# A change to a kernel

A Trainium2 kernel in Tile. Each change is traced through the code before it is run; then its result is given, and at the end why.

## The inputs

From the reference program:

~~~python
D_MODEL = 1024
BATCH = 1
SEQ = 512
DEPTH = 1
CHUNK = 64
CONV_W = 4
EPS = 1e-6
DN_HEADS = 4
DN_DK = 128
DN_DV = 128
DN_QK = DN_HEADS * DN_DK
DN_V = DN_HEADS * DN_DV
DN_CONV_CH = 2 * DN_QK + DN_V
ML_HEADS = 4
ML_DK = 64
ML_DV = 128
ML_QK = ML_HEADS * ML_DK
ML_V = ML_HEADS * ML_DV
D_MIX = DN_V + ML_V
OFF_DN_QKV = 0
OFF_DN_Z = OFF_DN_QKV + DN_CONV_CH
OFF_DN_B = OFF_DN_Z + DN_V
OFF_DN_A = OFF_DN_B + DN_HEADS
OFF_ML_QK = OFF_DN_A + DN_HEADS
OFF_ML_V = OFF_ML_QK + 2 * ML_QK
OFF_ML_O = OFF_ML_V + ML_V
OFF_ML_I = OFF_ML_O + ML_V
OFF_ML_F = OFF_ML_I + ML_HEADS
D_IN = OFF_ML_F + ML_HEADS
N_EXPERTS = 32
TOP_K = 4
D_FF = D_MODEL
SWIGLU_LIMIT = 7.0
SWIGLU_ALPHA = 1.702
MOE_BLOCK = 256
kernel_name = 'hymba_gdn_mlstm_moe_adaln_block'
~~~

The reference program's inputs, by name, type and shape:

~~~text
x: float32 [1, 512, 1024]
c: float32 [1, 1024]
w_ada: float32 [1, 1024, 6144]
b_ada: float32 [1, 6144]
norm_mix: float32 [1, 1024]
w_in: float32 [1, 1024, 3600]
dn_conv: float32 [1, 4, 1536]
dn_a_log: float32 [1, 4]
dn_dt_bias: float32 [1, 4]
dn_norm: float32 [1, 128]
ml_conv: float32 [1, 4, 512]
ml_i_bias: float32 [1, 4]
ml_f_bias: float32 [1, 4]
ml_norm: float32 [1, 512]
w_out: float32 [1, 1024, 1024]
norm_ffn: float32 [1, 1024]
w_router: float32 [1, 1024, 32]
b_router: float32 [1, 32]
w_gate_up: float32 [1, 32, 1024, 2048]
b_gate_up: float32 [1, 32, 2048]
w_down: float32 [1, 32, 1024, 1024]
b_down: float32 [1, 32, 1024]
w_ada_final: float32 [1024, 2048]
b_ada_final: float32 [2048]
norm_final: float32 [1024]
~~~

## The kernel

This version passes the check below. Parts that the changes do not touch are left out, as marked.

~~~python
import math
from contextlib import ExitStack
import concourse.bass as bass
import concourse.tile as tile
from concourse import mybir
F32 = mybir.dt.float32
F32R = mybir.dt.float32r
I32 = mybir.dt.int32
AF = mybir.ActivationFunctionType
ALU = mybir.AluOpType
ET = mybir.EngineType
AX = mybir.AxisListType
PSUM = bass.MemoryType.PSUM
DRAM = bass.MemoryType.DRAM
BIG = 1e30
EPS = 1e-6
# ... lines 17 to 26 stand in the diff
    return bass.AP(tensor=ap.tensor, offset=ap.offset + off, ap=pat)
def chain(*its):
    for i in its:
        yield from i
class Base:
    def __init__(s, ctx, tc, I, out):
        s.ctx, s.tc, s.nc, s.I, s.out = ctx, tc, tc.nc, I, out
# ... lines 34 to 44 left out
        s.reserve = 0
    def pause(s, n):
        for _ in range(n):
# ... lines 48 to 50 left out
    def slot(s, shape, dt=F32, name="slot"):
        s.live += 1
        assert s.live <= NSLOT, (name, s.live)
        s.note("+")
        return s.big.tile(shape, dt, name=name, tag="slot")
    def free(s, n=1):
        s.live -= n
        s.note("-")
    def t2(s, shape, dt=F32, name="t2"):
        return s.wk.tile(shape, dt, name=name, tag="t2")
# ... lines 61 to 64 left out
    def sm(s, shape, dt=F32, name="sm"):
        return s.smp.tile(shape, dt, name=name, tag="s%d" % (4 * math.prod(shape[1:])))
# ... lines 67 to 74 left out
    def fill(s, room=0):
        while s.live < NSLOT - room - s.reserve and s.pending and (s.ordered or s.pending[0][0][0] not in ("gu", "wd") or s.pending[0][0][1] == 0):
            s._load()
# ... lines 78 to 86 left out
    def get(s, key):
        while key not in s.ready:
            s.note("g")
            s._load()
        return s.ready.pop(key)
    def rsqrt(s, y, x, n):
        v = s.nc.vector
        ti = s.sm([128, n], I32, name="rsi")
        hs = s.sm([128, n], name="rsh")
        t = s.sm([128, n], name="rst")
        v.tensor_scalar(ti, x.bitcast(I32), 1, None, op0=ALU.logical_shift_right)
        v.tensor_scalar(y.bitcast(I32), ti, -1.0, 1597463007.0, op0=ALU.mult, op1=ALU.add)
        v.tensor_scalar(hs, x, -0.5, None, op0=ALU.mult)
        for _ in range(3):
            if n == 1:
                v.scalar_tensor_tensor(t, y, hs, y, op0=ALU.mult, op1=ALU.mult)
            else:
                v.tensor_mul(t, y, y)
                v.tensor_mul(t, t, hs)
            v.scalar_tensor_tensor(y, t, 1.5, y, op0=ALU.add, op1=ALU.mult)
    def setup(s):
        nc, tc, I, ctx = s.nc, s.tc, s.I, s.ctx
        s.cst = ctx.enter_context(tc.tile_pool(name="cst", bufs=1))
        s.fcx = ExitStack()
        s.smp = ctx.enter_context(tc.tile_pool(name="smp", bufs=7))
        s.big = ctx.enter_context(tc.tile_pool(name="big", bufs=NSLOT))
        s.drp = ctx.enter_context(tc.tile_pool(name="drp", bufs=1, space=DRAM))
        s.wk = s.fcx.enter_context(tc.tile_pool(name="wk", bufs=WK))
        s.fc = s.fcx.enter_context(tc.tile_pool(name="fc", bufs=1))
# ... lines 116 to 132 left out
        g.iota(jp, pattern=[[1, 128]], base=0, channel_multiplier=-1)
        pc = c.tile([128, 1], I32, name="pc")
        g.iota(pc, pattern=[[0, 1]], base=0, channel_multiplier=1)
        q4 = s.sm([128, 4], I32, name="q4")
        g.iota(q4, pattern=[[-32, 4]], base=0, channel_multiplier=1)
        b8 = c.tile([128, 8], I32, name="b8")
        g.iota(b8, pattern=[[-16, 8]], base=0, channel_multiplier=1)
        f16 = s.t2([128, 4, 16], I32, name="f16")
        g.iota(f16, pattern=[[1, 4], [0, 16]], base=0, channel_multiplier=0)
        io = s.cst.tile([128, 128], F32, name="io")
        g.iota(io, pattern=[[1, 128]], base=0, channel_multiplier=0, allow_small_or_imprecise_dtypes=True)
        s.io = io
# ... lines 145 to 160 left out
        small.append((s.dnw, dram(I["dn_norm"], 0, [[0, 128], [1, 128]])))
        s.mlw = c.tile([128, 512], F32, name="mlw")
        small.append((s.mlw, dram(I["ml_norm"], 0, [[0, 128], [1, 512]])))
        s.wr = c.tile([128, 8, 32], F32, name="wr")
        s.br = c.tile([1, 32], F32, name="br")
        small.append((s.wr, dram(I["w_router"], 0, [[32, 128], [128 * 32, 8], [1, 32]])))
        small.append((s.br, I["b_router"]))
        s.small = small
        s.pump()
        def cmp(shape, src, val, op, name, dt=F32, op1=None, v1=None, eng=v):
            t = (s.cst if name in ("ident", "Us") else c).tile(shape, dt, name=name)
# ... lines 172 to 174 left out
        s.ident = cmp([128, 128], jp, 0.0, ALU.is_equal, "ident")
        s.U = cmp([128, 128], jp, 0.0, ALU.is_ge, "U")
        s.Us = cmp([128, 128], jp, 0.0, ALU.is_gt, "Us")
        s.M1 = cmp([128, 128], jp, 0.0, ALU.is_lt, "M1", op1=ALU.mult, v1=BIG)
        s.M2 = cmp([128, 128], jp, 0.0, ALU.is_ge, "M2", op1=ALU.mult, v1=BIG)
        qb = s.sm([128, 4], name="bmt")
        v.tensor_scalar(qb, q4, 0.0, None, op0=ALU.is_ge)
        qc = s.sm([128, 4], name="bmt")
        v.tensor_scalar(qc, q4, 32.0, None, op0=ALU.is_lt)
        v.tensor_mul(qb, qb, qc)
        t = c.tile([128, 1], I32, name="pm")
        v.tensor_scalar(t, pc, 31, None, op0=ALU.bitwise_and)
        pmf = s.cst.tile([128, 1], F32, name="pmf")
        v.tensor_copy(pmf, t)
        s.pmf = pmf
# ... lines 190 to 196 stand in the diff
            n = len(range(lo, hi, st))
            g.iota(s.rp[:, lo:hi:st], pattern=[[d, n]], base=o, channel_multiplier=0, allow_small_or_imprecise_dtypes=True)
        s.tokc = s.cst.tile([128, 4], F32, name="tokc")
        g.iota(s.tokc, pattern=[[-128, 4]], base=4096, channel_multiplier=-1, allow_small_or_imprecise_dtypes=True)
        tq = s.sm([128, 1], I32, name="tq")
        v.tensor_scalar(tq, pc, 5, None, op0=ALU.logical_shift_right)
        s.qoff = s.cst.tile([128, 1], F32, name="qoff")
        v.tensor_copy(s.qoff, tq)
        v.tensor_scalar(s.qoff, s.qoff, 512.0, 4096.0, op0=ALU.mult, op1=ALU.add)
        tb = s.t2([8, 128], I32, name="tb")
        g.iota(tb, pattern=[[1, 4], [0, 32]], base=4, channel_multiplier=-1)
        v.tensor_scalar(tb, tb, 3, None, op0=ALU.bitwise_and)
        s.B8 = s.cst.tile([8, 128], F32R, name="B8")
        v.tensor_scalar(s.B8, tb, 0.0, None, op0=ALU.is_equal)
        s.SELg = cmp([128, 16], io[:, 0:16], pmf, ALU.is_equal, "SELg")
        t = c.tile([128, 1], I32, name="pb")
# ... lines 213 to 215 left out
        s.off16 = cmp([128, 4, 16], f16, pbf, ALU.is_equal, "off16", op1=ALU.mult, v1=-1.0)
        v.tensor_scalar(s.off16, s.off16, 1.0, None, op0=ALU.add)
        s.blk = c.tile([128, 8], F32, name="blk")
        v.tensor_scalar(s.blk, b8, 0.0, None, op0=ALU.is_ge)
# ... lines 220 to 224 left out
        s.one = s.cst.tile([128, 128], F32, name="one")
# ... lines 226 to 247 left out
        s.yd = s.drp.tile([ROWA[32], 1024], F32, name="yd")
        s.bgD = s.drp.tile([8, 32, 512], F32, name="bgD")
# ... lines 250 to 266 left out
        v, sc = nc.vector, nc.scalar
# ... lines 268 to 278 left out
    def ada_mm(s, gi, kk):
# ... lines 280 to 287 left out
        if kk == 7:
# ... lines 289 to 298 left out
            if gi:
                s.R[gi] = s.drp.tile([128, 512], F32, name=f"Rd{gi}")
                nc.gpsimd.dma_start(s.R[gi], t)
    def head(s):
        nc = s.nc
        v, sc, te = nc.vector, nc.scalar, nc.tensor
        ss = s.fc.tile([128, 4], F32, name="ssx")
        rs = s.fc.tile([128, 4], F32, name="rsx")
# ... lines 307 to 330 left out
        W, P = [s.unit_prep(UNITS[0], (v, nc.gpsimd))], []
# ... lines 332 to 365 left out
        W[0] = None
# ... lines 367 to 370 left out
        W[1] = None
# ... lines 372 to 380 left out
        v, sc, te = nc.vector, nc.scalar, nc.tensor
# ... lines 382 to 400 left out
        for kk in (2 * q, 2 * q + 1):
# ... lines 402 to 409 left out
        v, te = nc.vector, nc.tensor
        gps = s.b1([128, 512], name="gps")
        for kk in (0, 2, 4, 6, 1, 3, 5, 7):
# ... lines 413 to 427 left out
        v, sc = nc.vector, nc.scalar
# ... lines 429 to 442 left out
        sc.activation(e, e, AF.Exp, scale=-1.0)
# ... lines 444 to 459 left out
        nc.tensor.matmul(p, s.U, s.gl, start=True, stop=True)
# ... lines 461 to 469 left out
    def split(s, w, parts, engs=None):
# ... lines 471 to 477 left out
    def unit_prep(s, u, engs=None):
        return s.split(s.get(("win", u)), (slice(0, 4), slice(4, 8)), engs)
    def background(s):
        nc = s.nc
        te = nc.tensor
        adaq = [(g, k) for g in (1, 2, 3) for k in range(8)]
        W = {}
        W[2], W[3] = s.W0, s.W1
# ... lines 486 to 534 left out
        for _ in range(n):
            next(s.bg, None)
            s.pump()
    def late(s, name, shape):
# ... lines 539 to 545 left out
        v, sc = nc.vector, nc.scalar
# ... lines 547 to 557 left out
        sc.activation(a, p, AF.Copy, scale=w[3])
# ... lines 559 to 581 left out
        v, sc = nc.vector, nc.scalar
# ... lines 583 to 590 left out
        sc.activation(th, p, AF.Tanh, scale=0.5)
# ... lines 592 to 601 left out
UNITS = ["k0", "k1", "v0", "v1", "q0", "q1", "mq0", "mk0", "mv0", "mv1", "z0", "z1", "o0", "o1"]
# ... lines 603 to 605 left out
class Mixer(Base):
    def rownorm(s, kind, out, scale):
        yield from s.pause(2 if kind == "q" else 1)
        nc = s.nc
        v, sc, te = nc.vector, nc.scalar, nc.tensor
# ... lines 611 to 617 left out
        ss = s.t2([128, 512], name="ssr")
# ... lines 619 to 641 left out
    def dn_A(s, b):
        nc = s.nc
        v, sc, te = nc.vector, nc.scalar, nc.tensor
# ... lines 645 to 651 left out
        E = s.t2([128, 4, 128], name="E")
# ... lines 653 to 656 left out
        sc.activation(E, E, AF.Exp, scale=-1.0)
# ... lines 658 to 668 left out
    def dn_inv16(s):
# ... lines 670 to 678 left out
        W, W2 = s.t2([128, 2, 16, 16], name="inv"), s.t2([128, 2, 16, 16], name="inv")
# ... lines 680 to 709 left out
    def dn_inv(s, g):
        nc = s.nc
        v, sc, te = nc.vector, nc.scalar, nc.tensor
# ... lines 713 to 720 left out
        def of(t):
# ... lines 722 to 750 left out
        pw = s.b1([128, 8, 64], name="pi")
# ... lines 752 to 754 left out
        W = s.t2([128, 8, 64], name="iW")
        sc.copy(W[0:64], pw[0:64])
        yield
        pw = s.b1([128, 8, 64], name="pi")
# ... lines 759 to 765 left out
        v, te = nc.vector, nc.tensor
# ... lines 767 to 774 left out
        v, sc, te = nc.vector, nc.scalar, nc.tensor
# ... lines 776 to 793 left out
        s.last = b == 3
# ... lines 795 to 837 left out
        v, sc, te = nc.vector, nc.scalar, nc.tensor
# ... lines 839 to 870 left out
        sc.activation(s.em, s.em, AF.Exp, scale=-1.0)
# ... lines 872 to 879 left out
    def ml_P(s, h):
        nc = s.nc
        v, sc, te = nc.vector, nc.scalar, nc.tensor
# ... lines 883 to 886 left out
        E = s.t2([128, 4, 128], name="mE")
# ... lines 888 to 893 left out
        sc.activation(E, E, AF.Exp, scale=-1.0)
# ... lines 895 to 920 left out
    def ml_step(s, b):
        nc = s.nc
        v, sc, te = nc.vector, nc.scalar, nc.tensor
# ... lines 924 to 930 left out
        P = [s.b1([128, 2, 256], name="pnum") for _ in range(2)]
# ... lines 932 to 985 left out
    def tail_rows(s):
        nc = s.nc
        s.B1 = s.slot([128, 2, 1024], name="B1")
# ... lines 989 to 996 left out
        def scale2():
            for n in range(2):
                ns = slice(512 * n, 512 * n + 512)
# ... lines 1000 to 1015 left out
    def mix_T(s, b):
        nc = s.nc
        Y = []
# ... lines 1019 to 1029 left out
    def mix_first(s, Y, mid):
        te = s.nc.tensor
        P = [s.b2([128, 512], name="pmx") for _ in range(2)]
# ... lines 1033 to 1043 left out
    def mix_mm(s, n, Y, mid=None):
        te = s.nc.tensor
        ns = slice(512 * n, 512 * n + 512)
        p = s.b2([128, 512], name="pmx")
        for kk in range(8):
            yh, yl = Y[kk // 4][0][:, kk % 4, :], Y[kk // 4][1][:, kk % 4, :]
            wh, wl = s.wo[kk][0][:, ns], s.wo[kk][1][:, ns]
# ... lines 1051 to 1056 left out
    def mix_add(s, b, n, p, ms):
        v = s.nc.vector
        ns = slice(512 * n, 512 * n + 512)
# ... lines 1060 to 1063 left out
    def norm2(s, ms):
        rs = s.sm([128, 1], name="rs2")
        ss = s.sm([128, 1], name="ss2")
# ... lines 1067 to 1073 left out
        v, te = nc.vector, nc.tensor
# ... lines 1075 to 1088 left out
        for kk in range(8):
# ... lines 1090 to 1097 left out
        for kk in range(4):
# ... lines 1099 to 1105 left out
        for kk in range(8):
# ... lines 1107 to 1115 left out
        v, te = nc.vector, nc.tensor
        lg, m8, sel = s.lg[:, b, :], s.m8[:, b, :], s.sel[:, b, :]
        v.tensor_reduce(lg, p.rearrange("p (j e) -> p e j", j=4), axis=AX.X, op=ALU.add)
        v.scalar_tensor_tensor(lg, lg, rs, s.cv, op0=ALU.mult, op1=ALU.add)
# ... lines 1120 to 1127 left out
        v.tensor_reduce(nd, e4, axis=AX.X, op=ALU.add)
# ... lines 1129 to 1139 left out
    def h2_rows(s, b, rs, h2, n, eng):
# ... lines 1141 to 1143 left out
        ns = slice(512 * n, 512 * n + 512)
# ... lines 1145 to 1155 left out
        for _ in steps:
            s.tick(n)
    def front(s):
        nc, I = s.nc, s.I
        v, sc = nc.vector, nc.scalar
        s.setup()
        c = s.fc
        with s.tc.tile_pool(name="psf", bufs=1, space=PSUM) as ps:
# ... lines 1164 to 1175 left out
            s.S = c.tile([128, 4, 128], F32, name="S")
# ... lines 1177 to 1200 left out
            Y = s.mix_T(0)
            scale2 = s.tail_rows()
            s.load_x()
            s.xd = s.drp.tile([512, 1024], F32, name="xd").rearrange("(b p) d -> p b d", p=128)
# ... lines 1205 to 1209 left out
            for b in range(4):
# ... lines 1211 to 1230 left out
                if b < 3:
                    Y = Y1
# ... lines 1233 to 1238 left out
                rs = s.norm2(ms)
# ... lines 1240 to 1269 left out
class Block(Mixer):
    def scratch(s):
        sc = s.slot([128, 2048], name="sc")
# ... lines 1273 to 1275 left out
        s.ca, s.cb, s.pw = (sc[:, 128 * i:128 * i + 128].rearrange("p (b e) -> p b e", e=32) for i in range(3))
# ... lines 1277 to 1290 left out
    def lists(s):
# ... lines 1292 to 1299 left out
        s.idx = s.cst.tile([128, 6, 32], I32, name="idx")
        pos = s.sm([128, 4], name="pos0")
        nc.vector.scalar_tensor_tensor(pos, s.ex[:, :, 0], 1.0, s.sel[:, :, 0], op0=ALU.add, op1=ALU.mult)
        P = s.t2([128, 4, 128], name="P")
# ... lines 1304 to 1312 left out
    def rounds(s, a, b):
        v = s.nc.vector
        for r in range(a, b):
            t = s.L[:, 8 * r:8 * r + 8]
            v.max(t, s.keyT)
            if r < 23:
                v.match_replace(s.keyT, t, s.keyT, 0.0)
    def index(s, u, p):
        for q in range(4):
            s.nc.tensor.matmul(p[32 * q:32 * q + 32, 0:32], s.L[:, 32 * u:32 * u + 32], s.pm2, start=True, stop=True)
        s.nc.vector.tensor_scalar(s.idx[:, u], p[:, 0:32], -1.0, s.qoff, op0=ALU.mult, op1=ALU.add)
    def routing(s):
        nc, c = s.nc, s.cst
        v, sc, te = nc.vector, nc.scalar, nc.tensor
# ... lines 1327 to 1352 left out
        s.aT = s.B2[:, 1].rearrange("p (e u k t) -> p e u k t", e=2, u=2, k=8)
        s.xT = s.B1[:, 0].rearrange("p (e u k t) -> p e u k t", e=2, u=2, k=8)
        s.xTx = s.B1[:, 1].rearrange("p (u k t) -> p u k t", u=4, k=8)
        s.aTx = s.h2s.rearrange("p e (u k t) -> p e u k t", u=4, k=8)
# ... lines 1357 to 1360 left out
    def gather(s, dst, idx):
        s.nc.gpsimd.indirect_dma_start(dst, None, s.xd4.rearrange("q t c -> (q t) c"),
                                       bass.IndirectOffsetOnAxis(ap=idx, axis=0),
                                       bounds_check=2047, oob_is_err=False)
    def permute(s, out, x, p, xT):
        te = s.nc.tensor
# ... lines 1367 to 1371 left out
    def weights(s):
        nc, c = s.nc, s.mc
        v = nc.vector
        B = [128, 4, 32]
        cum = s.t2(B, name="cum")
        v.scalar_tensor_tensor(cum, s.ex, 1.0, s.sel, op0=ALU.add, op1=ALU.mult)
        s.pos = c.tile(B, F32, name="pos")
# ... lines 1379 to 1386 left out
        v.tensor_reduce(z, s.ex, axis=AX.X, op=ALU.add)
# ... lines 1388 to 1393 left out
        v.tensor_copy(s.pw, p)
        yield
        cf, cx = s.sm([128, 32], name="cf"), s.sm([128, 32], name="cx")
        R = s.place
        v.tensor_copy(cf, s.cnt)
        v.tensor_sub(cx, cf, R[:, 1])
        v.tensor_scalar(cx, cx, 0.0, None, op0=ALU.max)
        s.mx = c.tile([1, 1], I32, name="mx")
        v.tensor_reduce(s.mx, cx[0:1], axis=AX.X, op=ALU.max)
# ... lines 1403 to 1407 left out
        sel, row = s.sel, s.ex
        v.tensor_scalar(sel, s.pos, 0.0, None, op0=ALU.is_ge)
        def rows(i):
            return R[:, i].unsqueeze(1).to_broadcast(B)
        v.tensor_sub(cf, s.cx[:, 1], R[:, 4])
        v.tensor_add(row, s.pos, rows(2))
        v.tensor_tensor(s.lg, s.pos, rows(0), op=ALU.is_ge)
        v.tensor_mul(s.lg, s.lg, rows(3))
        v.tensor_add(row, row, s.lg)
        v.tensor_tensor(s.lg, s.pos, rows(1), op=ALU.is_ge)
        v.tensor_mul(s.lg, s.lg, cf.unsqueeze(1).to_broadcast(B))
        v.tensor_add(row, row, s.lg)
# ... lines 1420 to 1425 stand in the diff
            v.tensor_scalar(s.cb, s.ca, k + 1.0, None, op0=ALU.is_equal)
            v.tensor_mul(s.lg, s.cb, row)
            v.tensor_reduce(rid[:, :, k], s.lg, axis=AX.X, op=ALU.add)
            v.tensor_mul(s.cb, s.cb, s.pw)
            v.tensor_reduce(s.wk4[:, :, k], s.cb, axis=AX.X, op=ALU.add)
            if k % 2:
                yield
        s.rid = c.tile([128, 4, 4], I32, name="rid")
        v.tensor_copy(s.rid, rid)
        s.free()
        s.fill()
    def place_rows(s):
        g = s.nc.gpsimd
        s.place = s.mc.tile([128, 5, 32], F32, name="place")
        for e, (su, mu) in enumerate(UNITS_OF):
            b = ROWB[e] - 32 * su
            for i, n in enumerate((32 * su, 32 * mu, ROWA[e], b - ROWA[e], b + 32 * mu)):
                g.memset(s.place[:, i, e:e + 1], float(n))
    def moe_weights(s):
        gu, wd = s.I["w_gate_up"], s.I["w_down"]
        s.reg = {}
        def up(n, kk):
            return lambda: gu[0, bass.ds(s.expert(n), 1), 128 * kk:128 * kk + 128, :].rearrange("o p c -> (o p) c")
        def down(n, k):
            return lambda: wd[0, bass.ds(s.expert(n), 1), 256 * k:256 * k + 256, :].rearrange(
                "o (a p) c -> (o p) a c", a=2)
        def load_up(n):
            for kk in range(8):
                s.pending.append((("gu", n, kk), [128, 2048], up(n, kk)))
        def load_down(n):
            for k in range(4):
                s.pending.append((("wd", n, k), [128, 2, 1024], down(n, k)))
# ... lines 1458 to 1467 stand in the diff
        if n not in s.reg:
            while len(s.reg) > 2:
                del s.reg[min(s.reg)]
            s.reg[n] = s.nc.sync.value_load(s.perm[0:1, n:n + 1], min_val=0, max_val=31)
        return s.reg[n]
    def load_bias(s, n):
        t = s.bp.tile([8, 512], F32R, name="bias")
        e = s.nc.gpsimd.value_load(s.perm[0:1, n:n + 1], min_val=0, max_val=31) if n else 0
        s.nc.gpsimd.dma_start(t.bitcast(F32), s.bgD[:, bass.ds(e, 1), :].rearrange("j o c -> j (o c)"))
        return t
    def add_bias(s, U, bias):
        s.nc.tensor.matmul(U, s.B8, bias, start=True, stop=False)
    def up32(s, W, x, U, kk):
        w = W.rearrange("p (a j c) -> p a j c", j=4, c=32)
        for j in range(4):
            s.nc.tensor.matmul(U[32 * j:32 * j + 32, :], x[:, kk, :], w[:, :, j, :], start=False, stop=kk == 7)
    def act(s, U, n, aT):
# ... lines 1485 to 1487 left out
        v.tensor_scalar(g, U[:, :, 0:256], 7.0, None, op0=ALU.min)
        nc.scalar.activation(sg, g, AF.Sigmoid, scale=1.702)
        v.tensor_scalar(up, U[:, :, 256:512], 7.0, -7.0, op0=ALU.min, op1=ALU.max)
        v.tensor_mul(sg, sg, g)
        v.scalar_tensor_tensor(up, up, 1.0, sg, op0=ALU.add, op1=ALU.mult)
        v.transpose(aT.rearrange("p u k t -> p (u k t)"), up.rearrange("p u c -> p (u c)"))
    def act_all(s, U, E, n, a, ax):
        s.act(U[:, 0:min(n, 2)], min(n, 2), a[:, 0:min(n, 2)])
        if n > 2:
            s.act(E[:, 0:n - 2], n - 2, ax[:, 0:n - 2])
    def down32(s, W, a, y, kt, start):
        for j in range(4):
            s.nc.tensor.matmul(y[32 * j:32 * j + 32, :], a[:, kt, :], W[:, kt % 2, 256 * j:256 * j + 256],
                               start=start, stop=kt == 7)
    def scaled(s, y, t):
        s.nc.vector.tensor_mul(t, y, s.g2j)
# ... lines 1504 to 1506 left out
    def count(s, e, engs):
        return s.nc.values_load(s.cnt[0:1, e:e + 1], engines=engs, min_val=0, max_val=512,
                                skip_runtime_bounds_check_because="a count of 512 tokens")
    def more(s, e, step, c=None):
# ... lines 1511 to 1526 left out
    def up(s, e, mid=None):
        nc = s.nc
        su, mu = UNITS_OF[e]
        U = s.u([128, 2, 512], "U")
        E = s.e([128, 4, 512], "E") if mu > 2 else None
# ... lines 1532 to 1534 left out
        bias = s.bias.pop(e)
# ... lines 1536 to 1540 left out
        if e == 0:
            W = [s.get(("gu", 0, kk)) for kk in range(4)]
# ... lines 1543 to 1545 left out
            for kk in range(8):
                w = W[kk] if kk < 4 else s.get(("gu", 0, kk))
                for u in range(2 if kk < 4 else 0, 4):
                    s.up32(w, xs[u], outs[u], kk)
# ... lines 1550 to 1552 left out
            s.act_all(U, E, 4, a, ax)
            return
        if mu == su:
            for kk in range(8):
                w = s.get(("gu", e, kk))
                for u in range(su):
                    s.up32(w, xs[u], outs[u], kk)
                done()
            s.act_all(U, E, su, a, ax)
            return
        for k0 in (0, 4):
            W = {kk: s.get(("gu", e, kk)) for kk in range(k0, k0 + 4)}
            for kk in W:
                for u in range(su):
                    s.up32(W[kk], xs[u], outs[u], kk)
            if k0:
                s.act_all(U, E, su, a, ax)
            def step(u):
                if k0 == 0:
                    s.add_bias(outs[u], bias)
                for kk in W:
                    s.up32(W[kk], xs[u], outs[u], kk)
                if k0:
                    t = a[:, u:u + 1] if u < 2 else ax[:, u - 2:u - 1]
                    s.act((U[:, u:u + 1] if u < 2 else E[:, u - 2:u - 1]), 1, t)
# ... lines 1578 to 1583 stand in the diff
        W = []
        for u0 in range(0, su, 2):
            us = range(u0, min(u0 + 2, su))
            ys = [s.y([128, 256], "y") for u in us]
            for kt in range(8):
                if kt % 2 == 0 and u0 == 0:
                    W.append(s.get(("wd", e, kt // 2)))
                for u in us:
                    s.down32(W[kt // 2], at[u], ys[u - u0], kt, kt == 0)
                if kt % 2 and us.stop == mu:
                    W[kt // 2] = None
                    s.free()
                    s.fill()
            t = s.yp.tile([128, 2, 256], F32, name="ys")[:, 0:len(us)]
            for u in us:
                s.scaled(ys[u - u0], t[:, u - u0])
            r = ROWA[e] + 32 * u0
            s.send(t, s.yd[r:r + 32 * len(us)])
        if mu > su:
            ym = s.yp.tile([128, 2, 256], F32, name="ym", bufs=1)
            def step(u):
                y = s.y([128, 256], "y")
                for kt in range(8):
                    s.down32(W[kt // 2], at[u], y, kt, kt == 0)
                s.scaled(y, ym[:, u - su])
            s.more(e, step)
            del W
            s.free(4)
            s.fill()
            def rows(u):
                r = ROWB[e] + 32 * (u - su)
                s.send(ym[:, u - su:u - su + 1], s.yd[r:r + 32])
            s.more(e, rows, s.count(e, [ET.Pool]))
    def moe(s):
        nc = s.nc
        engs = [ET.PE, ET.Activation, ET.DVE]
        s.bias, s.c = {}, {}
        todo = s.weights()
        s.bias[0] = s.load_bias(0)
        s.turn(0)
        nc.vector.transpose(s.xTx[:, 0:2].rearrange("p u k t -> p (u k t)"), s.XG[:, 1].rearrange("p u c -> p (u c)"))
        s.rounds(2, 8)
        def mid():
            for u in range(2):
# ... lines 1628 to 1634 stand in the diff
                r = slice(32 * j, 32 * j + 32)
                g.tensor_copy(s.g2j[r], s.B2[r, 1, 256 * j:256 * j + 256])
# ... lines 1637 to 1687 stand in the diff
            with tc.For_i(0, 32, 1):
                oh = s.sm([128, 32], name="oh")
                ie = s.sm([1, 3], I32, name="ie")
                pos = s.sm([128, 4], name="posc")
                t = s.t2([128, 4, 32], name="oht")
                r = s.sm([128, 1], name="ohr")
                v.tensor_scalar(oh, s.io[:, 0:32], cur, None, op0=ALU.is_equal)
                def at(x):
                    v.tensor_mul(t[:, 0], x, oh)
                    v.tensor_reduce(r, t[:, 0], axis=AX.X, op=ALU.add)
                v.tensor_mul(t, s.pos, oh.unsqueeze(1).to_broadcast([128, 4, 32]))
                v.tensor_reduce(pos, t, axis=AX.X, op=ALU.add)
                at(s.place[:, 1])
                v.tensor_scalar(pos, pos, r, None, op0=ALU.subtract)
                for i in range(2):
                    at(s.cx[:, i])
                    v.tensor_copy(ie[:, 2 * i:2 * i + 1], r[0:1])
                v.tensor_copy(t[0:1, 1], s.perm)
                v.tensor_mul(t[0:1, 0], t[0:1, 1], oh[0:1])
                v.tensor_reduce(r[0:1], t[0:1, 0], axis=AX.X, op=ALU.add)
# ... lines 1708 to 1714 stand in the diff
                        P = s.t2([128, 4, 128], name="P")
                        for b in range(4):
                            v.tensor_scalar(P[:, b], s.io, 128.0 * g, pos[:, b:b + 1], op0=ALU.add, op1=ALU.is_equal)
                        p = s.y([128, 4], "y")
                        for u in range(4):
                            for b in range(4):
                                for q in range(4):
                                    te.matmul(p[32 * q:32 * q + 32, u:u + 1], P[:, b, 32 * u:32 * u + 32], s.tokc[:, b:b + 1],
                                              start=b == 0, stop=b == 3)
                        ix = s.sm([128, 4], I32, name="ix")
                        v.tensor_scalar(ix, p, -1.0, s.qoff, op0=ALU.mult, op1=ALU.add)
                        for u in range(4):
                            nc.gpsimd.indirect_dma_start(s.XGx[:, u], None, s.xd4.rearrange("q t c -> (q t) c"),
# ... lines 1728 to 1766 stand in the diff
            t = s.slot([128, 2, 1024], name="x")
            s.nc.sync.dma_start(t, s.xd[:, 2 * a:2 * a + 2])
            s.x += [t[:, 0], t[:, 1]]
    def bdown(s):
        nc = s.nc
# ... lines 1772 to 1774 left out
        s.wT = s.mc.tile([32, 4, 128], F32, name="wT")
        nc.scalar.copy(s.wT, p[0:32])
        t = s.slot([32, 2, 1024], name="bd")
        nc.sync.dma_start(t[:, 0], s.I["b_down"][0] if len(s.I["b_down"].shape) == 3 else s.I["b_down"])
        nc.sync.dma_start(t[:, 1].rearrange("p (j n) -> p j n", j=2), dram(s.R[2], 64 * 512, [[0, 32], [32 * 512, 2], [1, 512]]))
        nc.gpsimd.tensor_mul(t[:, 0], t[:, 0], t[:, 1])
        s.bd = t[:, 0]
    def bias_down(s):
        for b in range(4):
            for n in range(2):
                ns = slice(512 * n, 512 * n + 512)
# ... lines 1786 to 1827 stand in the diff
        s.fcx.close()
        with tc.tile_pool(name="psm", bufs=1, space=PSUM) as ps:
            s.u = lambda sh, n: ps.tile(sh, F32, name=n, tag="u", bufs=1)
            s.e = lambda sh, n: ps.tile(sh, F32, name=n, tag="e", bufs=1)
            s.y = lambda sh, n: ps.tile(sh, F32, name=n, tag="y", bufs=2)
            with tc.tile_pool(name="wkm", bufs=3) as s.wk, tc.tile_pool(name="mc", bufs=1) as s.mc, \
                    tc.tile_pool(name="bp", bufs=2) as s.bp, tc.tile_pool(name="ap", bufs=2) as s.ap, \
                    tc.tile_pool(name="yp", bufs=2) as s.yp:
# ... lines 1836 to 1844 stand in the diff
def kernel(**inputs):
    import numpy as np
    import concourse.bacc as bacc
    from concourse.bass_utils import run_bass_kernel_spmd
    nc = bacc.Bacc("TRN2", target_bir_lowering=False, num_devices=1)
    arrays, I = {}, {}
    for name in _INS:
        a = np.ascontiguousarray(inputs[name])
        arrays["in_" + name] = a
        I[name] = nc.dram_tensor("in_" + name, a.shape, mybir.dt.from_np(a.dtype), kind="ExternalInput").ap()
    out = nc.dram_tensor("out_0", (1, 512, 1024), F32, kind="ExternalOutput").ap()
    with tile.TileContext(nc) as tc, ExitStack() as ctx:
        ctx.enter_context(tc.manual_schedule())
        Block(ctx, tc, I, out).all()
    return run_bass_kernel_spmd(nc, [arrays], core_ids=[0]).results[0]["out_0"]
~~~

## The check

Each version is built for the chip and then run in the instruction-level simulator with its race detector on. The run must end, and the outputs must be finite and agree with the reference within bounds. A version can fail by a data race, a semaphore race, a deadlock, NaN or inf, wrong values, a read of memory that it has not written, or a refusal by the build. The simulator fills memory that was never written with NaN and refuses most reads of bytes that still belong to an earlier tile. Tile gives a tile its slot at its first write; tiles of one tag take their slots in the order in which the code first writes them, while other ready work may be reordered; a deadlock over slots is found when the kernel is built.

## Change 1, to the kernel above

~~~diff
--- before.py
+++ after.py
@@ -17,10 +17,10 @@
 NSLOT = 20
 WK = 12
 SMALL = {1: 4, 3: 4, 5: 5, 6: 3}
-ORDER = [(0, 1, 1, 1, 0), (1, 2, 1, 1, 31), (31, 32, 1, 1, 30), (5, 16, 5, 1, 1), (18, 19, 1, 1, 4), (21, 30, 2, 1, 5), (22, 31, 2, -1, 14), (2, 5, 1, -1, 29), (6, 10, 1, -1, 26), (11, 15, 1, -1, 22), (16, 18, 1, -1, 18), (19, 21, 1, -1, 16)]
+ORDER = [(0, 1, 1, 1, 0), (1, 5, 1, -1, 29), (5, 16, 5, 1, 1), (18, 19, 1, 1, 4), (21, 30, 2, 1, 5), (22, 29, 2, -1, 13), (6, 10, 1, -1, 25), (11, 15, 1, -1, 21), (16, 18, 1, -1, 17), (19, 21, 1, -1, 15), (30, 32, 1, -1, 31)]
 RANK = [o + d * ((n - lo) // st) for n in range(32) for lo, hi, st, d, o in ORDER if n in range(lo, hi, st)]
 PLAN = [10, 0, 1, 1, 2, 2, 2, 0, 0, 0, 3, 0, 1, 0, 0, 0, 3, 0, 1, 0, 0, 0, 3, 0, 1, 0, 0, 0, 3, 0, 0, 0, 0, 0, 3, 0, 1, 0, 0, 0, 2, 0, 0, 0, 0, 0, 3, 0, 1, 0, 0, 0, 3, 0, 0, 0, 0, 0, 0, 0, 1, 0, 0, 0, 0, 0, 0, 0, 0, 0, 2, 0, 0, 0, 0, 1, 0, 0, 0, 0, 0, 0, 0, 0, 0, 0, 0, 0, 0, 0, 0, 0, 0, 0, 0, 0, 0, 0, 0, 0, 0, 0, 0, 0, 0, 0, 0, 0, 0, 0, 0, 0, 0, 0, 0, 0, 0, 0, 0, 0, 0, 0, 0, 0, 0, 0, 0, 0, 0, 0, 0, 0, 0, 0, 0, 0, 0, 0, 0, 0, 0, 0, 0, 0, 0, 0, 0, 0, 0, 0, 0, 0, 0, 0, 0, 0, 0, 0, 0, 0, 0, 0, 0, 0, 0, 0, 0, 0, 0, 0, 0, 0, 0, 0, 0, 0, 0, 0, 0, 0, 0, 0, 0, 0, 0, 0, 0, 0, 0, 0, 0]
-UNITS_OF = [[(4, 4), (4, 6), (3, 4), (2, 3), (2, 2), (1, 2)][sum(r >= k for k in (1, 5, 10, 16, 26))] for r in RANK]
+UNITS_OF = [[(4, 4), (4, 6), (3, 4), (2, 3), (2, 2), (1, 2), (1, 1)][sum(r >= k for k in (1, 5, 10, 16, 26, 30))] for r in RANK]
 ROWB = [2432 + 32 * sum(m - a for a, m in UNITS_OF[:n]) for n in range(32)]
 ROWA = [2432 + 32 * sum(m - a for a, m in UNITS_OF) + 32 * sum(a for a, m in UNITS_OF[:n]) for n in range(33)]
 def dram(ap, off, pat):
@@ -190,7 +190,7 @@
         s.keyr = c.tile([128, 32], F32, name="kr")
         v.tensor_scalar(s.keyr, io[:, 0:32], 0.0, 1e6, op0=ALU.is_equal, op1=ALU.mult)
         v.tensor_sub(s.keyr, s.keyr, io[:, 0:32])
-        s.m32 = c.tile([128, 32], F32, name="m32")
+        s.m32 = s.cst.tile([128, 32], F32, name="m32")
         v.tensor_scalar(s.m32, io[:, 0:32], pmf, None, op0=ALU.is_equal)
         s.rp = c.tile([128, 32], F32, name="rp")
         for lo, hi, st, d, o in ORDER:
@@ -1420,6 +1420,12 @@
         for b in range(4):
             v.tensor_tensor_scan(s.ca[:, b, :], s.one[:, 0:32], sel[:, b, :], 0.0, ALU.mult, ALU.add)
         v.tensor_mul(s.ca, s.ca, sel)
+        s.wl = c.tile([128, 4, 2], F32, name="wl")
+        v.tensor_copy(s.wl, s.pw[:, :, 30:32])
+        late = s.sm([128, 4, 2], name="late")
+        v.tensor_scalar(late, s.pos[:, :, 30:32], 32.0, None, op0=ALU.is_ge)
+        v.tensor_mul(row[:, :, 30:32], row[:, :, 30:32], late)
+        v.tensor_mul(s.pw[:, :, 30:32], s.pw[:, :, 30:32], late)
         rid = s.sm([128, 4, 4], name="ridf")
         s.wk4 = c.tile([128, 4, 4], F32, name="wk4")
         for k in range(4):
@@ -1458,10 +1464,13 @@
         load_up(0)
         load_down(0)
         load_up(1)
-        for n in range(2, 32):
+        for n in range(2, 30):
             load_up(n)
             load_down(n - 1)
-        load_down(31)
+        load_down(29)
+        for n in (30, 31):
+            load_up(n)
+            load_down(n)
     def expert(s, n):
         if n == 0:
             return 0
@@ -1578,6 +1587,19 @@
             s.more(e, step)
             del W
             done(4)
+    def down_last(s, e):
+        y = s.y([128, 256], "y")
+        for kt in range(8):
+            if kt % 2 == 0:
+                w = s.get(("wd", e, kt // 2))
+            s.down32(w, s.aT[:, e % 2, 0], y, kt, kt == 0)
+            if kt % 2:
+                w = None
+                s.free()
+                s.fill()
+        t = s.yp.tile([128, 2, 256], F32, name="ys")
+        s.scaled(y, t[:, 0])
+        return t
     def down(s, e):
         su, mu = UNITS_OF[e]
         at = [s.aT[:, e % 2, u] if u < 2 else s.aTx[:, e % 2, u - 2] for u in range(mu)]
@@ -1628,7 +1650,6 @@
                 s.index(u, s.y([128, 32], "y"))
                 s.gather(s.XG[:, 1, u], s.idx[:, u, 1:2])
             s.bias[1] = s.load_bias(1)
-            s.rounds(8, 24)
             g = nc.gpsimd
             g.memset(s.XGx, 0.0)
             for j in range(4):
@@ -1637,51 +1658,55 @@
             s.place_rows()
         s.up(0, mid)
         s.turn(1)
-        for u in range(2, 6):
-            s.index(u, s.y([128, 32], "y"))
         s.c[1] = s.count(1, engs)
-        next(todo)
         for e in range(1, 32):
             if e < 31:
                 for u in range(2):
                     s.gather(s.XG[:, (e + 1) % 2, u], s.idx[:, u, e + 1:e + 2])
                 s.gather_more(e + 1)
                 s.bias[e + 1] = s.load_bias(e + 1)
-            if e == 30:
-                s.reserve = 0
+            if e == 28:
+                s.reserve = 3
+            if e == 29:
                 s.load_xd()
                 s.bdown()
-            if e == 29:
-                s.reserve = 3
+                s.reserve = 6
+            if e == 30:
+                s.last_slots()
+                s.reserve = 0
+                s.overflow()
+                for k in range(4):
+                    s.fetch(k)
             s.up(e)
             if e < 31:
                 s.turn(e + 1)
                 s.turn_more(e + 1)
-            if e == 31:
-                early = [s.fetch(0), s.fetch(1)]
-            if e < 31 and UNITS_OF[e + 1][1] > UNITS_OF[e + 1][0]:
-                s.c[e + 1] = s.count(e + 1, engs)
-            s.down(e - 1)
+                if UNITS_OF[e + 1][1] > UNITS_OF[e + 1][0]:
+                    s.c[e + 1] = s.count(e + 1, engs)
+            if e < 30:
+                s.down(e - 1)
+            if e == 29:
+                s.down(29)
+                s.bias_down()
+            if e == 1:
+                s.rounds(8, 16)
+            if e == 2:
+                s.rounds(16, 24)
+            if e == 3:
+                for u in range(2, 6):
+                    s.index(u, s.y([128, 32], "y"))
             next(todo, None)
             if e == 30:
-                s.bias_down()
-        for k in range(2):
-            s.combine(k, early.pop(0))
-            s.free(2)
-        early = s.fetch(2)
-        s.B3 = s.slot([128, 2, 1024], name="B3")
-        for h in range(2):
-            s.nc.sync.dma_start(s.B3[:, h].rearrange("p (j n) -> p j n", j=2),
-                                dram(s.R[3], 64 * 512 * (1 - h), [[0, 128], [32 * 512, 2], [1, 512]]))
-        s.down(31)
-        s.combine(2, early)
-        s.free(2)
+                y = s.down_last(30)
+                s.late_prep()
+                s.late_add(30, y)
+                s.norm_all()
+                s.late_rows()
+        s.late_end(s.down_last(31))
     def overflow(s):
         nc, tc, c, I = s.nc, s.tc, s.mc, s.I
         v, te = nc.vector, nc.tensor
         m = nc.values_load(s.mx, min_val=0, max_val=512, skip_runtime_bounds_check_because="a count of 512 tokens")
-        W = [s.big.tile([128, 2048], F32, name="wov", tag="slot") for _ in range(8)]
-        D = [t.rearrange("p (a b) -> p a b", a=2) for t in W]
         with tc.If(m > 0):
             cur = s.sm([128, 1], name="cur")
             v.memset(cur, 0.0)
@@ -1708,7 +1733,7 @@
                 v.tensor_copy(ie[:, 1:2], r[0:1])
                 n = nc.values_load(ie[:, 0:1], min_val=0, max_val=512,
                                    skip_runtime_bounds_check_because="a count of 512 tokens")
-                e = nc.scalar.value_load(ie[:, 1:2], min_val=0, max_val=31)
+                e = nc.sync.value_load(ie[:, 1:2], min_val=0, max_val=31)
                 y0 = nc.gpsimd.value_load(ie[:, 2:3], min_val=0, max_val=2048)
                 def group(g):
                     with tc.If(n > 128 * g):
@@ -1728,39 +1753,42 @@
                                                          bass.IndirectOffsetOnAxis(ap=ix[:, u:u + 1], axis=0),
                                                          bounds_check=2047, oob_is_err=False)
                             v.transpose(s.xTx[:, u].rearrange("p k t -> p (k t)"), s.XGx[:, u])
-                        bias = s.bp.tile([8, 512], F32R, name="bias")
-                        nc.scalar.dma_start(bias.bitcast(F32), s.bgD[:, bass.ds(e, 1), :].rearrange("j o c -> j (o c)"))
+                        bias = s.t2([8, 512], F32R, name="ovb")
+                        nc.sync.dma_start(bias.bitcast(F32), s.bgD[:, bass.ds(e, 1), :].rearrange("j o c -> j (o c)"))
                         E = s.e([128, 4, 512], "E")
-                        for kk in range(8):
-                            nc.scalar.dma_start(W[kk], I["w_gate_up"][0, bass.ds(e, 1), 128 * kk:128 * kk + 128, :].rearrange(
-                                "o p c -> (o p) c"))
                         for u in range(4):
                             s.add_bias(E[:, u], bias)
-                            for kk in range(8):
-                                s.up32(W[kk], s.xTx[:, u], E[:, u], kk)
+                        for kk in range(8):
+                            for h in range(4):
+                                w = s.t2([128, 512], name="wov")
+                                nc.sync.dma_start(w, I["w_gate_up"][0, bass.ds(e, 1), 128 * kk:128 * kk + 128, 512 * h:512 * h + 512].rearrange(
+                                    "o p c -> (o p) c"))
+                                w = w.rearrange("p (a j c) -> p a j c", j=4, c=32)
+                                for u in range(4):
+                                    for j in range(4):
+                                        te.matmul(E[32 * j:32 * j + 32, u, 128 * h:128 * h + 128], s.xTx[:, u, kk, :], w[:, :, j, :],
+                                                  start=False, stop=kk == 7 and h == 3)
+                        for u in range(4):
                             s.act(E[:, u:u + 1], 1, s.aTx[:, 0, u:u + 1])
-                        for k in range(4):
-                            nc.scalar.dma_start(D[k], I["w_down"][0, bass.ds(e, 1), 256 * k:256 * k + 256, :].rearrange(
-                                "o (a p) c -> (o p) a c", a=2))
+                        Y = s.e([128, 4, 512], "E")
+                        for kt in range(8):
+                            for h in range(2):
+                                w = s.t2([128, 512], name="wov")
+                                nc.sync.dma_start(w, I["w_down"][0, bass.ds(e, 1), 128 * kt:128 * kt + 128, 512 * h:512 * h + 512].rearrange(
+                                    "o p c -> (o p) c"))
+                                for u in range(4):
+                                    for j in (2 * h, 2 * h + 1):
+                                        te.matmul(Y[32 * j:32 * j + 32, u, 0:256], s.aTx[:, 0, u, kt, :], w[:, 256 * (j % 2):256 * (j % 2) + 256],
+                                                  start=kt == 0, stop=kt == 7)
                         for u in range(4):
-                            y = s.y([128, 256], "y")
-                            for kt in range(8):
-                                s.down32(D[kt // 2], s.aTx[:, 0, u], y, kt, kt == 0)
                             o = 128 * g + 32 * u
                             t = s.yp.tile([128, 2, 256], F32, name="ys")[:, 0:1]
-                            s.scaled(y, t[:, 0])
+                            s.scaled(Y[:, u, 0:256], t[:, 0])
                             s.send(t, s.yd[o:o + 2080][bass.ds(y0, 32), :])
                         if g < 2:
                             group(g + 1)
                 group(0)
                 v.tensor_scalar(cur, cur, 1.0, None, op0=ALU.add)
-            for b in range(4):
-                nc.sync.dma_start(s.x[b], s.xd[:, b])
-            s.bias_down()
-            for k in range(4):
-                s.fetch(k, s.yk)
-                if k < 3:
-                    s.combine(k, s.yk)
     def load_xd(s):
         s.x = []
         for a in range(2):
@@ -1786,42 +1814,101 @@
                 p = s.y([128, 512], "y")
                 s.nc.tensor.matmul(p, s.wT[:, b, :], s.bd[:, ns], start=True, stop=True)
                 s.nc.vector.tensor_add(s.x[b][:, ns], s.x[b][:, ns], p)
-    def fetch(s, k, ys=None):
-        if ys is None:
-            ys = []
-            for a in range(2):
-                t = s.slot([128, 2, 1024], name="yk")
-                ys += [t[:, 0], t[:, 1]]
-        for b in range(4):
-            s.nc.gpsimd.indirect_dma_start(ys[b], None, s.yd[0:ROWA[29 + k]],
+    def last_slots(s):
+        s.yk = []
+        for a in range(4):
+            t = s.slot([128, 2, 1024], name="yk")
+            s.yk += [t[:, 0], t[:, 1]]
+        s.B3 = s.slot([128, 2, 1024], name="B3")
+        for h in range(2):
+            s.nc.sync.dma_start(s.B3[:, h].rearrange("p (j n) -> p j n", j=2),
+                                dram(s.R[3], 64 * 512 * (1 - h), [[0, 128], [32 * 512, 2], [1, 512]]))
+        t = s.slot([128, 2048], name="last")
+        s.io5, s.PT, s.zl = t[:, 0:512], t[:, 512:1024], t[:, 1664:1920]
+        s.P1 = t[:, 1024:1152].rearrange("p (b t) -> p b t", b=4)
+        s.sj = t[:, 1152:1664].rearrange("p (h c) -> p h c", h=2)
+        s.nc.gpsimd.iota(s.io5, pattern=[[1, 512]], base=0, channel_multiplier=0, allow_small_or_imprecise_dtypes=True)
+    def fetch(s, k):
+        ys = s.yk[4 * (k % 2):4 * (k % 2) + 4]
+        for b in range(4):
+            s.nc.gpsimd.indirect_dma_start(ys[b], None, s.yd[0:ROWA[30]],
                                            bass.IndirectOffsetOnAxis(ap=s.rid[:, b, k:k + 1], axis=0))
-        return ys
-    def combine(s, k, ys):
         for b in range(4):
             s.nc.vector.scalar_tensor_tensor(s.x[b], ys[b], s.wk4[:, b, k:k + 1], s.x[b], op0=ALU.mult, op1=ALU.add)
-    def final(s):
-        nc = s.nc
-        v, sc, g = nc.vector, nc.scalar, nc.gpsimd
+    def late_prep(s):
+        nc = s.nc
+        v, c = nc.vector, s.mc
+        tf, q5 = s.sm([128, 2], name="tf"), s.sm([128, 1], name="q5")
+        v.tensor_scalar(q5, s.qoff, -4096.0, None, op0=ALU.add)
+        v.tensor_copy(tf, s.idx[:, 0, 30:32])
+        v.tensor_scalar(tf, tf, q5, None, op0=ALU.subtract)
+        v.tensor_scalar(s.PT, s.io5, tf[:, 0:1], None, op0=ALU.is_equal)
+        for b in range(4):
+            v.tensor_scalar(s.P1[:, b], s.io[:, 0:32], s.pos[:, b, 31:32], None, op0=ALU.is_equal)
+        f = s.sm([128, 1], name="of")
+        v.tensor_scalar(f, tf[:, 1:2], 4.0, None, op0=ALU.mult)
+        v.scalar_tensor_tensor(f, q5, 1.0 / 512, f, op0=ALU.mult, op1=ALU.add)
+        s.oidx = c.tile([128, 1], I32, name="oidx")
+        v.tensor_copy(s.oidx, f)
+        for h in range(2):
+            for j in range(4):
+                r = slice(32 * j, 32 * j + 32)
+                nc.gpsimd.tensor_copy(s.sj[r, h], s.B3[r, h, 256 * j:256 * j + 256])
+    def late_add(s, e, y):
+        for b in range(4):
+            for n in range(2):
+                p = s.y([128, 512], "y")
+                for j in (2 * n, 2 * n + 1):
+                    r = slice(32 * j, 32 * j + 32)
+                    s.nc.tensor.matmul(p[:, 256 * (j % 2):256 * (j % 2) + 256], s.PT[r, 128 * b:128 * b + 128], y[r, 0],
+                                       start=True, stop=True)
+                ns = slice(512 * n, 512 * n + 512)
+                s.nc.vector.scalar_tensor_tensor(s.x[b][:, ns], p, s.wl[:, b, e - 30:e - 29], s.x[b][:, ns], op0=ALU.mult, op1=ALU.add)
+    def norm_all(s):
+        nc = s.nc
+        v, sc = nc.vector, nc.scalar
         ov = s.out.rearrange("o (b p) d -> p (o b) d", p=128)
-        ss, rs = s.mc.tile([128, 4, 2], F32, name="ssf"), s.mc.tile([128, 4], F32, name="rsf")
-        B3 = s.B3
-        for b in range(4):
-            y, x = s.yk[b], s.x[b]
-            j2 = s.big.tile([128, 1024], F32, name="jq", tag="slot")
-            for n in range(2):
-                ns = slice(512 * n, 512 * n + 512)
-                v.scalar_tensor_tensor(x[:, ns], y[:, ns], s.wk4[:, b, 3:4], x[:, ns], op0=ALU.mult, op1=ALU.add)
-                sc.activation(j2[:, ns], x[:, ns], AF.Square, scale=1.0 / 32, accum_out=ss[:, b, n:n + 1])
-            t = s.sm([128, 1], name="nst")
-            c = slice(b, b + 1)
-            v.tensor_scalar(t, ss[:, b, 0:1], ss[:, b, 1:2], EPS, op0=ALU.add, op1=ALU.add)
-            s.rsqrt(rs[:, c], t, 1)
-            j = s.big.tile([128, 1024], F32, name="fj", tag="slot")
-            for n in range(2):
-                h = slice(512 * n, 512 * n + 512)
-                v.scalar_tensor_tensor(j[:, h], x[:, h], rs[:, c], B3[:, 0, h], op0=ALU.mult, op1=ALU.mult)
-                (v if b == 3 and n == 0 else g).tensor_add(j[:, h], j[:, h], B3[:, 1, h])
-                (sc, nc.sync)[n].dma_start(ov[:, b, h], j[:, h])
+        ss, rs = s.mc.tile([128, 4], F32, name="ssf"), s.mc.tile([128, 4], F32, name="rsf")
+        for b in range(4):
+            sc.activation(s.yk[b], s.x[b], AF.Square, scale=1.0 / 32, accum_out=ss[:, b:b + 1])
+        v.tensor_scalar(ss, ss, EPS, None, op0=ALU.add)
+        s.rsqrt(rs, ss, 4)
+        for b in range(4):
+            j = s.yk[b]
+            v.scalar_tensor_tensor(j, s.x[b], rs[:, b:b + 1], s.B3[:, 0], op0=ALU.mult, op1=ALU.mult)
+            v.tensor_add(j, j, s.B3[:, 1])
+            sc.dma_start(ov[:, b], j)
+    def late_rows(s):
+        te = s.nc.tensor
+        p = s.u([128, 2, 512], "U")
+        s.xl = p[:, 0, 0:256]
+        w = p[:, 1, 0:1]
+        for b in range(4):
+            for j in range(4):
+                te.matmul(s.xl[32 * j:32 * j + 32, :], s.P1[:, b], s.x[b][:, 256 * j:256 * j + 256], start=b == 0, stop=b == 3)
+        for b in range(4):
+            for j in range(4):
+                te.matmul(w[32 * j:32 * j + 32, :], s.P1[:, b], s.wl[:, b, 1:2], start=b == 0, stop=b == 3)
+        s.ws = s.mc.tile([128, 1], F32, name="ws")
+        s.nc.vector.tensor_copy(s.ws, w)
+        s.nc.vector.tensor_copy(s.zl, s.xl)
+    def late_end(s, y):
+        nc = s.nc
+        v = nc.vector
+        z = s.zl
+        v.scalar_tensor_tensor(z, y[:, 0], s.ws, z, op0=ALU.mult, op1=ALU.add)
+        ss, rs = s.sm([128, 1], name="ssl"), s.sm([128, 1], name="rsl")
+        nc.scalar.activation(y[:, 1], z, AF.Square, scale=1.0 / 32, accum_out=ss)
+        p = s.y([128, 1], "y")
+        for j in range(4):
+            nc.tensor.matmul(p[32 * j:32 * j + 32, :], s.m32, ss, start=True, stop=True)
+        t = s.sm([128, 1], name="nst")
+        v.tensor_scalar(t, p, EPS, None, op0=ALU.add)
+        s.rsqrt(rs, t, 1)
+        v.scalar_tensor_tensor(z, z, rs, s.sj[:, 0], op0=ALU.mult, op1=ALU.mult)
+        v.tensor_add(z, z, s.sj[:, 1])
+        nc.gpsimd.indirect_dma_start(s.out.rearrange("o t (q c) -> (o t q) c", q=4), bass.IndirectOffsetOnAxis(ap=s.oidx, axis=0),
+                                     z, None, bounds_check=2047, oob_is_err=False)
     def all(s):
         s.front()
         tc = s.tc
@@ -1836,9 +1923,6 @@
                 s.XGx = s.mc.tile([128, 4, 256], F32, name="XGx")
                 s.g2j = s.mc.tile([128, 256], F32, name="g2j")
                 s.moe()
-                s.yk = s.fetch(3)
-                s.overflow()
-                s.final()
 _INS = ["x", "c", "w_ada", "b_ada", "norm_mix", "w_in", "dn_conv", "dn_a_log", "dn_dt_bias", "dn_norm",
         "ml_conv", "ml_i_bias", "ml_f_bias", "ml_norm", "w_out", "norm_ffn", "w_router", "b_router",
         "w_gate_up", "b_gate_up", "w_down", "b_down", "w_ada_final", "b_ada_final", "norm_final"]
~~~

### Trace

1. The hunks, in order.
- `ORDER`/`UNITS_OF`: positions 30 and 31 get ranks 31 and 30 and units (1, 1); `ROWA`, `ROWB` follow.
- `m32` moves from `fc` to `cst`.
- `weights`: adds `wl` and `late`; masks `row` and `pw` at columns 30:32.
- `moe_weights`: new tail order of the slot loads.
- `down_last`: one "y" tile, one "ys" tile.
- `moe`: `rounds(8, 24)` and `index(2..5)` move to e = 1, 2, 3; one `next(todo)` goes; `reserve` is 3, 6, 0; `overflow` and `fetch` run at e = 30.
- `overflow`: weights through `t2`, sync queue, sliced matmuls into tag "e".
- `last_slots`, `fetch`, `late_prep`, `late_add`, `norm_all`, `late_rows`, `late_end` replace `combine` and `final`.

2. Is `RANK` still a permutation? Positions 1-4 give 29, 28, 27, 26; 5, 10, 15 give 1, 2, 3; 18 gives 4; 21..29 odd give 5..9; 22..28 even give 13..10; 6-9 give 25..22; 11-14 give 21..18; 16-17 give 17, 16; 19-20 give 15, 14; 30-31 give 31, 30. Every rank 0..31 appears once.

3. Does anything read `idx[:, 2:6]` before e = 3? Positions 1-4 are (1, 2), 5 is (4, 6). `gather_more(5)` is issued at the head of e = 4, after `index(2..5)` at the end of e = 3. `rounds(2, 8)` fills `L[:, 0:64]` with rounds 0-1, which covers u = 0, 1. The body of `gather_more` is left out; with mu = 2 it has no unit above 1 to fetch.

4. Does `weights` still finish? One `next` per trip gives 31 calls. The printed yields are three, others are left out. `rid`, `wl`, `place` and `mx` are first needed at e = 30, `cnt` as before.

5. Slot count, `NSLOT = 20`. At e = 28 `reserve = 3` holds `fill` at 17. At e = 29 two "x" slots and "bd" bring live to at most 20; `reserve = 6` then holds `fill` at 14. `up(29)` frees 8, `down(28)` and `down(29)` free 4 each, with `get` loading what is absent. `last_slots` adds 4 + 1 + 1 = 6, giving at most 20. Persistent at that point: B1, B2, x twice, bd, six new, plus whatever holds `h2s` and `XG` (left out). `up(30)` with mu == su takes one slot per kk, so it fits. First-write order: the "yk" tiles are created before B3 and "last" but first written in `fetch`; all are counted in `live`, so the 20 buffers suffice.

6. Masked rows. For a token at position 30 or 31 with `pos` < 32, `row` and `pw` become 0, so `fetch` gathers `yd` row 0 with weight 0. If row 0 were never written, the weight 0 would not make the NaN there harmless. Rows 0..2431 look like the overflow area (`s.yd[o:o + 2080][bass.ds(y0, 32), :]`). Lines 250-266, after `s.yd` is created, are left out, so whether `yd` is cleared cannot be settled here; it stays an open risk of NaN or of an unwritten read. It depends on a token being routed to those two experts.

7. Overflow, gate/up matmuls. The passing `up32` views W as `p (a j c)` with a = 16, so output column a·32 + c comes from source column a·128 + j·32 + c. The slice `512 * h` holds a = 4h..4h+3, landing in `128 * h:128 * h + 128`. The mapping agrees. `add_bias` starts each bank `E[:, u]` over all 128 partitions, the rest accumulate. `stop=kk == 7 and h == 3` marks only the last column slice; the Trainium skill, PSUM — Partial Sum Buffer, gives `last_mm` no observable effect. Down: `Y[32j:32j+32, u, 0:256]` has one bank per u and one quadrant per j, so each `start=kt == 0` clears only its own region. Tag "e" has one buffer; Y is written after the four `act` reads of E. The "wkm" pool has 3 buffers: `t` (oht) and `P` are dead before `ovb`, and `ovb` dies after the four `add_bias`, ahead of the weight loads. No cycle is visible.

8. `late_rows`. `s.xl` is bank 0 of U and `w` bank 1, each written per quadrant j with `start=b == 0`; contraction is over partitions 0-127 in every matmul, so these are column tiles only. Both reads are on the vector engine after the group. This closes at `p[:, 1, 0:1]` being a separate bank.

9. `late_add`, by hand. b = 0, n = 0: `p = s.y([128, 512], "y")` is 2 KiB per partition, one bank.
- j = 0: lhsT `PT[0:32, 0:128]`, rhs `y[0:32, 0]`, K = 32, row tile 0, output `p[:, 0:256]`, all 128 partitions.
- j = 1: lhsT `PT[32:64, 0:128]`, rhs `y[32:64, 0]`, row tile 32, output `p[:, 256:512]`, same bank, same four quadrants.
- n = 1: row tiles 64 and 96 into the next "y" bank. The last trip, b = 3, n = 1, repeats that.
The flags are harmless: the second `start=True` clears bits only and nothing accumulates. The question is ordering. Both matmuls are adjacent on TensorE and write one tile, and Tile puts no semaphore between these two TensorE instructions; they have queue order only. The Trainium skill, TensorE: Matmul & The Clock Gate, states that matmuls in distinct row groups run concurrently, starting within about 4 ns. The Trainium skill, PSUM — Partial Sum Buffer, states that different row tiles may not access one bank at the same time and that software must separate them, with a collision error measured from 4 columns up. Here each write is 256 columns. No line between the two `matmul` calls waits. This is a bank conflict on every trip, outside any `If`, so on every schedule.

10. Is that pattern new? `down32`, `up32` and `index` put outputs at `32 * j` partitions with operands starting at partition 0: column tiles, which may share a bank. Only `late_add` slices operands by `r`.

11. `late_end`. `s.m32` is [128, 32] with `m32[p, i] = (i == p % 32)`, so the matmul sums the four quarter sums of a token; `cst` keeps it alive past `fcx.close()`. `oidx` = 4·token + quarter, at most 2047; empty entries give 4·4096 and are dropped by `bounds_check`. The scatter writes `out` after the `norm_all` DMAs; both access `s.out`, and the scatter names the whole tensor, so a write-after-write edge is expected, though it comes after step 9 anyway. Tag "y" with two buffers: `ys` tiles y30 and y31 do not overlap beyond two.

12. Weighing. Step 6 is an open risk met earlier in program order, but it rests on lines left out. Slots and overflow show no printed fault. Step 9 is certain from the printed lines: two row tiles write one PSUM bank with queue order only. The forecast is a PSUM bank conflict in `late_add`, reported as a race, with a refusal at build time as the second possibility and a pass only if such writes get serialized.

Verdict before the run: it fails with a data race (chance of passing: 22 in 100).

### Result

The version failed with a data race.

~~~text
PsumBankConflict: PSUM bank conflict (core 0): PE WRITE(y_16463) and the earlier PE WRITE(y_16463) both use PSUM bank 7, partitions 0-31, and nothing orders them: the earlier instruction is PE instruction #7071 and engine PE is only synchronized with PE instructions through #7070. PSUM collision: two Tensor Engine matmuls from different row tiles (stationary operands at SBUF partitions 0 and 32, tiling mode 32x128) write the same PSUM bank quadrant (partitions 0-127 and 0-127) without ordering. The PE array runs different row tiles of one tiling mode concurrently; on trn2 this is NRT error 1004 (PSUM_COLLISION) at 4 or more fp32 columns per matmul and silently wrong sums at 1-2 columns.
Prior Instruction I-16464 :  PE Matmult wait:S[DVE_49]>=1378 out=[dt.float32@y_16463_set:[[512, 128], [1, 256]]] in=[dt.float32@ys_16438_set:[[512, 32], [1, 256]], dt.float32@last_13514_set+512:[[2048, 32], [1, 128]]] start_tensor_calc=True stop_tensor_calc=True tile_size=(32, 128) tile_position=(0, 0) 
Current Instruction I-16465 :  PE Matmult out=[dt.float32@y_16463_set+256:[[512, 128], [1, 256]]] in=[dt.float32@ys_16438_set+16384:[[512, 32], [1, 256]], dt.float32@last_13514_set+66048:[[2048, 32], [1, 128]]] start_tensor_calc=True stop_tensor_calc=True tile_size=(32, 128) tile_position=(32, 0)  update:S[PE_49]+=2
~~~

## Trying a fix

Step 9 found it. The message's tile `y_16463`, bank 7, is `p` in `late_add`; PE #7071 is the j = 0 matmul, and the current one is j = 1, at stationary partition 32. Each row tile needs its own PSUM tile.

~~~diff
--- before.py
+++ after.py
@@ -1857,11 +1857,9 @@
     def late_add(s, e, y):
         for b in range(4):
-            for n in range(2):
-                p = s.y([128, 512], "y")
-                for j in (2 * n, 2 * n + 1):
-                    r = slice(32 * j, 32 * j + 32)
-                    s.nc.tensor.matmul(p[:, 256 * (j % 2):256 * (j % 2) + 256], s.PT[r, 128 * b:128 * b + 128], y[r, 0],
-                                       start=True, stop=True)
-                ns = slice(512 * n, 512 * n + 512)
+            for j in range(4):
+                p = s.y([128, 256], "y")
+                r = slice(32 * j, 32 * j + 32)
+                s.nc.tensor.matmul(p, s.PT[r, 128 * b:128 * b + 128], y[r, 0], start=True, stop=True)
+                ns = slice(256 * j, 256 * j + 256)
                 s.nc.vector.scalar_tensor_tensor(s.x[b][:, ns], p, s.wl[:, b, e - 30:e - 29], s.x[b][:, ns], op0=ALU.mult, op1=ALU.add)
     def norm_all(s):
~~~

Neighbouring row tiles now write different banks, since each `y` tile is padded to one bank. With two buffers, j = 2 reuses j = 0's bank only after the vector engine has read it, so a semaphore chain orders them. The banks stay at 2 + 4 + 2 = 8, and the four column ranges cover `x[b]` once. The open risk is step 6: `yd` row 0 may hold NaN. Later code such as `late_end` may also hide a fault. Chance of passing: 82 in 100.

The patched version passed the check.

The run confirms that giving each row tile its own `p = s.y([128, 256], "y")` cures the fault; the patched version was not run on a chip. It gives up an overlap: j = 2 waits for the vector read of j = 0. "Each row tile needs its own PSUM tile" is too strong, since an ordering wait between the two writes would also do. No other printed matmul slices its contraction rows. `yd` row 0 caused no failure in this run.

## Why change 1 failed

The deciding rule is in the message and on the PSUM page that step 9 cites, which agree: different row tiles of one tiling mode must not write one bank quadrant unsynchronised, disjoint columns or not. Both give error 1004 from 4 fp32 columns per matmul; these write 256, so a chip would be harmed too. Before the change the printed `up32`, `down32` and `index` were column tiles whose operands start at partition 0.

The trace in hindsight. Step 9 decided it.

Step 10's "Only `late_add` slices operands by `r`" holds for the printed matmuls, which are its subject. Step 11 is false at "empty entries give 4·4096": the result is `4 * 4096` plus the quarter, 16384 to 16387, still above 2047. Step 4 is false in listing `place` among what is first needed at e = 30: `weights` itself reads it earlier, in `v.tensor_sub(cx, cf, R[:, 1])` with `R = s.place`. Step 11 also puts the `ys` tiles under tag "y": they come from the pool `s.yp`, which has two buffers of its own.

Steps 3 to 6 rested partly on left-out lines; step 11's write-after-write edge was a guess. The build neither refused nor serialized the pair. The patched version keeps the masking, `fetch`, the slot counts and the scatter, so those doubts did not fail in the simulator.

To carry over. When a change slices a matmul's operands at partitions 32·j, check which bank and quadrants each row tile writes. Different row tiles of one tiling mode writing one bank quadrant can collide even at disjoint columns unless a wait or an explicit drain orders the writes; queue order on TensorE alone does not separate them.
